# A change to a kernel

A Trainium2 kernel in raw Bass. Each change is traced through the code before it is run; then its result is given, and at the end why.

## The inputs

From the reference program:

~~~python
D_MODEL = 1024
BATCH = 1
SEQ = 512
DEPTH = 2
CHUNK = 64
HGRN_BLOCK = 16
SB_BLOCK = 128
N_EVEN = (DEPTH + 1) // 2
N_ODD = DEPTH // 2
A_HEADS = 4
A_DK = 128
A_DV = 128
A_QK = A_HEADS * A_DK
A_V = A_HEADS * A_DV
B_HEADS = 4
B_HD = 128
B_WIDTH = B_HEADS * B_HD
P_EVEN = 2 * A_QK + 2 * A_V + 3 * B_WIDTH
MIX_EVEN = A_V + B_WIDTH
C_HEADS = 8
C_DQK = 64
C_DV = 128
C_QK = C_HEADS * C_DQK
C_V = C_HEADS * C_DV
C_CONV = 4
P_ODD = 2 * C_QK + 2 * C_V + 2 * C_HEADS
FFN_DIM = 2816
FFN_CONV = 3
EPS = 1e-6
DEPTH_2 = 1
HEAD_DIM = 64
N_HEADS = D_MODEL // HEAD_DIM
N_HEADS_A = N_HEADS // 2
N_HEADS_B = N_HEADS - N_HEADS_A
DILATED_CONFIGS = ((128, 1), (512, 4), (2048, 16))
BLOCK = 128
KV_RANK = D_MODEL // 8
IDX_HEADS = 8
IDX_DIM = 64
IDX_SCALE = (IDX_HEADS * IDX_DIM) ** -0.5
TOPK_MAX = 256
D_FF = -(-8 * D_MODEL // (3 * 256)) * 256
D_IN = sum(SPLITS)
_drawn_inputs = setup_inputs
def setup_inputs(seed=0):
    out = dict(first_inputs(seed))
    for name, value in second_inputs(seed + 1).items():
        if name != "x":
            out[name + "_2"] = value
    return out
def setup_inputs(seed=0):
    import zlib
    import numpy as np
    out = dict(_drawn_inputs(seed))
    spreads = {}
    factors = {'norm_mix_g': 4.187,
     'norm_ffn_g': 4.337,
     'hgrn_norm_g': 7.382,
     'odd_conv_b': 7.48,
     'odd_norm_g': 8.0,
     'ffn_conv_b': 5.152,
     'b_ada_2': 3.361,
     'g_attn_2': 3.771,
     'kv_norm_g_2': 8.0,
     'g_ffn_2': 8.0,
     'g_final_2': 2.791}
    for name, (base, spread) in spreads.items():
        noise = np.random.default_rng([zlib.crc32(name.encode()), seed]).standard_normal(out[name].shape)
        drawn = base * np.exp(spread * noise) if base else spread * noise
        out[name] = jnp.asarray(drawn.astype(out[name].dtype))
    for name, factor in factors.items():
        out[name] = (out[name] * factor).astype(out[name].dtype)
    return out
~~~

## The kernel

This version passes the check below. Parts that the changes do not touch are left out, as marked.

~~~python
from contextlib import ExitStack
import numpy as np
import concourse.bass as bass
from concourse import mybir
F32 = mybir.dt.float32
F32R = mybir.dt.float32r
U8 = mybir.dt.uint8
ALU = mybir.AluOpType
ACT = mybir.ActivationFunctionType
ds = bass.ds
P = 128
D = 1024
T = 512
KT = D // P
NTB = T // P
FF = 2816
FT = FF // P
EPS = 1e-6
CHUNK = 1024
RAW = 2
SPL = 4
TRI = sum(T - P * i for i in range(NTB))
# ... lines 23 to 26 left out
COLS = [("ada_b", 144), ("norm_mix_g", 16), ("norm_ffn_g", 16), ("hgrn_g", 4),
        ("oconv_w", 32), ("oconv_b", 8), ("onorm_g", 8), ("fconv_w", 132), ("fconv_b", 44),
        ("final_g", 8), ("g_attn", 8), ("kv_g", 1), ("g_ffn", 8), ("g_final", 8), ("eps", 1), ("gate_b", 2)]
COL = {}
NCOL = 0
# ... lines 32 to 38 stand in the diff
          ("down2", 24, (2, 2, 2, 2))]
N0, G0 = {}, {}
NCHUNK = 0
_g = (1, 1, 1, 1)
for _name, _n, _u in PHASES:
    N0[_name], G0[_name] = NCHUNK, _g
    NCHUNK += _n
# ... lines 46 to 52 stand in the diff
BANK_I = [(0, 0), (1, 0), (2, 0), (1, 384)]
BANK_J = [(1, 384), (2, 0), (1, 0), (0, 0)]
def slopes():
    s = 2.0 ** (-8.0 * (np.arange(N_HEADS, dtype=np.float32) + 1.0) / N_HEADS)
    return [float(v) for v in s[0::2]], [float(v) for v in s[1::2]]
# ... lines 58 to 64 left out
EARLY_HEADS = 6
# ... lines 66 to 73 left out
NMASK = 11
# ... lines 75 to 87 left out
    mult = (dist >= 0) * ((dist <= 128).astype(int) + (dist % 4 == 0) + (dist % 16 == 0))
# ... lines 89 to 114 left out
def build(nc, x_in, wstream, adastream, c_in, cols_in, const_in, mask_in, gatew_in, wiw_in, wuk_in, wuv_in, out):
    with ExitStack() as ctx:
        def sem(name):
            return ctx.enter_context(nc.semaphore(name))
        def sb(name, shape, dt=F32, where=ctx):
            return where.enter_context(nc.sbuf_tensor(name, shape, dt))
# ... lines 121 to 126 left out
        cact = sb("c_act", [P, 2, D])
# ... lines 128 to 131 left out
        masks = sb("masks", [P, NMASK, P], U8)
        sqt = sb("sq_tile", [P, 2, T])
# ... lines 134 to 136 left out
        rms = sb("rms", [P, 32])
        rst = sb("rstd", [P, 32])
        work = sb("work", [P, 4, T])
        G = [ctx.enter_context(nc.psum_tensor(f"gemm{i}", [P, T], F32)) for i in range(4)]
        M = [ctx.enter_context(nc.psum_tensor(f"mix{i}", [P, T], F32)) for i in range(4)]
        normps = M[2]
        rstdps = M[3]
        def const(name, n=128, rows=P):
            return cst[0:rows, CST[name]:CST[name] + n]
        def col(name, i=0, n=1):
            return cols[:, ds(COL[name] + i, n)]
        with ExitStack() as r:
            Hhi = sb("h_hi", [P, KT, T], F32R, r)
            Hlo = sb("h_lo", [P, KT, T], F32R, r)
            Phi = sb("p_hi", [P, FT, T], F32R, r)
            Plo = sb("p_lo", [P, FT, T], F32R, r)
        with ExitStack() as r:
            sb("a_over_h", [P, 2 * KT * T], F32, r)
# ... lines 155 to 170 stand in the diff
            OE = sb("o_e", [P, 2, TRI], F32, r)
            OW = sb("o_w", [P, 2, TRI], F32, r)
            QK = sb("o_qk", [P, 8, T], F32, r)
            OG = sb("o_og", [P, 8, T], F32, r)
# ... lines 175 to 189 left out
            with ExitStack() as gates:
                GMR = sb("o_gm_hilo", [PAIR, T], F32R, gates)
                GIR = sb("o_gi_hilo", [PAIR, T], F32R, gates)
# ... lines 193 to 219 left out
        mask_loaded = sem("mask_loaded")
        c_loaded = [sem(f"c_loaded{m}") for m in range(2)]
# ... lines 222 to 230 left out
        pe_done = sem("pe_done")
        gfree = [sem(f"gemm_free{i}") for i in range(4)]
# ... lines 233 to 241 left out
        hhi_ready = sem("h_hi_tiles")
        h_ready = sem("h_tiles")
# ... lines 244 to 247 left out
        dve_step = sem("dve_step")
        act_step = sem("act_step")
        out_done = sem("out_done")
        S = {}
        def sig(name):
            if name not in S:
                S[name] = sem(name)
            return S[name]
        block = ctx.enter_context(nc.Block())
        FILL = {"even_in": 0, "even_out": 1, "ffn0": 2, "odd_in": 3, "odd_out": 4, "ffn1": 5,
                "idx_in": 6, "attn_out": 7, "ffn2": 8}
        def early(queue, k):
            queue.dma_start(ada_early[:, 2 * k:2 * k + 2, :], adastream[2 * k:2 * k + 2].rearrange("a p n -> p a n")).then_inc(ada_first[k], 16)
        @block.sync
        def _(sp):
            for m in range(2):
                sp.dma_start(X[:, 2 * m:2 * m + 2, :], x_in[:, 2 * m:2 * m + 2, :]).then_inc(x_loaded[m], 16)
            def ada(a, slot):
                sp.wait_ge(ada_used, a - ADA_SLOTS + 1)
                sp.dma_start(ada_raw[:, slot, :], adastream[ds(a, 1)].rearrange("a p n -> p (a n)")).then_inc(ada_loaded[slot], 16)
            def weights(n, slot, wait):
                if wait:
                    sp.wait_ge(w_split, n - RAW + 1)
                sp.dma_start(raw[:, slot, :], wstream[ds(n, 1)].rearrange("a p n -> p (a n)")).then_inc(raw_loaded[slot], 16)
# ... lines 272 to 292 stand in the diff
            ahead(34, 45, 25)
            first = 4 * 45 + 2 * RAW
            with sp.Fori(0, (NCHUNK - first) // 4) as b:
                for u in range(4):
                    weights(4 * b + first + u, u % RAW, True)
            for u in range((NCHUNK - first) % 4):
                weights(first + (NCHUNK - first) // 4 * 4 + u, u % RAW, True)
            for k in range(KT):
                sp.wait_ge(sig("x_normed"), KT + k + 1)
                sp.dma_start(out[:, k, :], X[:, k, :]).then_inc(out_done, 16)
            sp.wait_ge(out_done, 16 * KT)
        @block.gpsimd
        def _(pool):
            def split_at(n, it, u, wait):
                s = u % SPL
                pool.wait_ge(raw_loaded[u % RAW], 16 * (4 // RAW) * it + 16 * (u // RAW) + 16)
# ... lines 309 to 324 left out
        def _(pe):
# ... lines 326 to 329 left out
            def tile_chunk(n, s, bank, uses):
                pe.wait_ge(w_split, n + 1)
                pe.wait_ge(gfree[bank], uses)
                for k in range(KT):
                    mm = three(G[bank][:], whi[s][:, k * P:(k + 1) * P], wlo[s][:, k * P:(k + 1) * P],
                               Hhi[:, k, :], Hlo[:, k, :], k == 0, k == KT - 1)
                mm.then_inc(pe_done, 1)
            def token_body(n, s0, uses, between=None):
                for u in range(4):
                    if u and between is not None:
                        between(u)
                    s = (s0 + u) % SPL
                    pe.wait_ge(w_split, n + u + 1)
                    for j in range(NTB):
                        if u == 0:
                            pe.wait_ge(gfree[j], uses[j])
                        for kk in range(2):
                            k = 2 * u + kk
                            a, b = Hhi[:, k, j * P:(j + 1) * P], Hlo[:, k, j * P:(j + 1) * P]
                            wh, wl = whi[s][:, kk * T:(kk + 1) * T], wlo[s][:, kk * T:(kk + 1) * T]
                            pe.matmul(G[j][:], a, wh, start=(k == 0), stop=False)
                            pe.matmul(G[j][:], a, wl, start=False, stop=False)
                            mm = pe.matmul(G[j][:], b, wh, start=False, stop=(k == KT - 1))
                    mm.then_inc(pe_done, 1)
# ... lines 354 to 368 left out
            def tiles(phase, bodies, done=0, wide=2):
                if done == 0 and phase in FILL:
                    first_tiles(phase, FILL[phase], wide)
                    for u in range(wide, 4):
                        tile_chunk(N0[phase] + u, (N0[phase] + u) % SPL, u, G0[phase][u])
                    first = 1
                else:
                    first = 0
                if bodies > first:
                    with pe.Fori(first, bodies) as i:
                        for u in range(4):
                            tile_chunk(4 * i + N0[phase] + 4 * done + u, (N0[phase] + u) % SPL, u, i + G0[phase][u] + done)
# ... lines 381 to 402 left out
                    mm = pe.matmul(normps[:, c0 + j:c0 + j + 1], tile[:, j * P:(j + 1) * P], const("ones")[:, 0:1],
                                   start=first and j == 0, stop=last, skip_group_check=True)
# ... lines 405 to 420 left out
                pe.matmul(ps[:], const("ones"), tile[:], start=True, stop=True).then_inc(rstd_bc, 1)
# ... lines 422 to 432 left out
            for m in range(KT):
                pe.wait_ge(sq_ready, m + 1)
                partial_sums(0, sqt[:, m % 2, :], m == 0, m == KT - 1).then_inc(sq_added if m < KT - 1 else norm_sum, 1)
            keep_warm(WARM[1])
            bc[0] += 1
# ... lines 438 to 537 stand in the diff
            down("down0", 0)
            norm(2)
            tiles("odd_in", 2)
            pe.wait_ge(sig("gw_split"), 1)
            for k in range(KT):
                w = slice(GW * k, GW * k + GW)
# ... lines 544 to 579 left out
            def mvalues(h):
# ... lines 581 to 589 left out
                pe.matmul(M[0][0:8, :], head_row(h), work[:, 2 + h % 2, :], start=(h == 0), stop=True,
                          skip_group_check=True).then_inc(sig("mden"), 1)
# ... lines 592 to 609 left out
            def minv_spread(h):
# ... lines 611 to 618 left out
                src = GMR if h < EARLY_HEADS else GIR
# ... lines 620 to 755 left out
        def _(dve):
# ... lines 757 to 760 left out
            def ada_chunks(q, turn, us, c):
                if us[0] == 0:
                    dve.wait_ge(mod_added, q - 3)
                for u in us:
                    dve.wait_ge(ada_loaded[u], 16 * turn + 16)
                    product_sum(ada_raw[:, u, :], c, 0.0, modsum[:, u:u + 1])
                if us[-1] == 3:
                    dve.wait_ge(ada_used, 4 * q + 4)
                    dve.tensor_tensor(modv[:, ds(4 * q, 4)], modsum[:], cols[:, ds(4 * q + COL["ada_b"], 4)], ALU.add).then_inc(mod_added, 1)
            C1, C2 = cact[:, 0, :], cact[:, 1, :]
# ... lines 771 to 836 left out
            def first_low(k):
                dve.wait_ge(hhi_ready, k + 1)
                dve.tensor_tensor(Hlo[:, k, :], work[:, k % 4, :], Hhi[:, k, :].bitcast(F32), ALU.subtract).then_inc(h_ready, 1)
# ... lines 840 to 851 left out
            first_scaled(1)
            for k in range(KT):
                if k + 2 < KT:
# ... lines 855 to 892 stand in the diff
                g, hh = halves(GD, B), halves(HG[:], B)
                n = 2048 // (2 * B)
                tot_odd = g[:, :, 1, B - 1:B].broadcast_to([P, n, B])
                tot_even = g[:, :, 0, B - 1:B].broadcast_to([P, n, B])
# ... lines 897 to 916 stand in the diff
                    dve.wait_ge(sig("kp_init"), 1)
                    dve.memset(rms[:, 31:32], 0.0).then_inc(sig("lvl_qk"), 1)
                if L < 9:
# ... lines 920 to 952 stand in the diff
            def normed_x(r, g, bank=rstdps, done=False):
                if not done:
                    rms_n[0] += 1
# ... lines 956 to 974 left out
            residual_tiles("even_out", 1, 16)
# ... lines 976 to 1190 left out
            def bias(g):
# ... lines 1192 to 1250 left out
        def _(act):
# ... lines 1252 to 1254 left out
            def square(m, slot):
                act.activation(sqt[:, slot, :], X[:, ds(m, 1), :].rearrange("p a t -> p (a t)"), ACT.Square).then_inc(sq_ready, 1)
            def norm(r, fill, shift, table=None):
                nrm[0] += 1
                act.wait_ge(norm_sum, nrm[0])
                act.activation(rms[:, 0:4], normps[:, 0:4], ACT.Sqrt, bias=col("eps"), scale=1.0 / D).then_inc(rms_ready, 1)
# ... lines 1261 to 1263 left out
            def high_tiles(shift):
                for k in range(KT):
                    act.wait_ge(t_ready, scaled[0] + k + 1)
                    act.activation(Hhi[:, k, :], work[:, k % 4, :], ACT.Identity, bias=modv[:, shift + k:shift + k + 1]).then_inc(hhi_ready, 1)
                scaled[0] += KT
            act.dma_start(cact[:, 0, :], c_in[:, 0, :]).then_inc(c_loaded[0], 16)
            for m in range(2, 4):
# ... lines 1271 to 1280 stand in the diff
                if m % 2 == 0:
                    act.wait_ge(x_loaded[m // 2], 16)
                if m >= 2:
# ... lines 1284 to 1289 stand in the diff
            act.activation(rms[:, 0:4], normps[:, 0:4], ACT.Sqrt, bias=col("eps"), scale=1.0 / D).then_inc(rms_ready, 1)
            for k in range(KT):
                act.wait_ge(sig("first_gain"), k + 1)
                act.wait_ge(sig("first_scaled"), k + 1)
                if k >= 4:
                    act.wait_ge(h_ready, k - 3)
                link(act.activation(work[:, k % 4, :], XN[:, k, :], ACT.Identity, scale=acol[:, k:k + 1], bias=modv[:, k:k + 1]))
                act.activation(Hhi[:, k, :], work[:, k % 4, :], ACT.Copy).then_inc(hhi_ready, 1)
            act.wait_ge(c_loaded[1], 16)
            act.activation(cact[:, 1, :], cact[:, 1, :], ACT.Silu).then_inc(cact_ready, 1)
            def empty(c, tile, scale=1.0):
                act.wait_ge(pe_done, N0["even_in"] + c + 1)
                act.activation(PT[:, tile, :], G[c % 4][:], ACT.Copy, scale=scale).then_inc(gfree[c % 4], 1)
            for c in range(8):
                empty(c, 8 + c)
            for u in range(4):
                act.wait_ge(gfree[u], G0["even_in"][u] + 2)
            act.activation(KK[:], PT[:, 12:16, :], ACT.Sigmoid, scale=-1.0)
# ... lines 1308 to 1379 stand in the diff
                    for u in range(4):
                        act.wait_ge(gfree[u], i + G0[phase][u] + 1)
                        act.wait_ge(sq_added, 4 * i + KT * r + u - 1)
                        square(4 * i + u, u % 2)
                        if gain is not None:
                            act.wait_ge(gsq_added, 4 * i + u + 1)
                            act.activation(work[:, u % 2, :], X[:, ds(4 * i + u, 1), :].rearrange("p a t -> p (a t)"), ACT.Square,
                                           scale=cols[:, ds(4 * i + gain + u, 1)]).then_inc(gsq_ready, 1)
            squares(1, "even_out")
            norm(1, 2, 24, ACT.Gelu_apprx_tanh)
            def ffn(phase, f, taps, bias):
                with act.Fori(0, 11) as i:
                    for jj in range(2):
# ... lines 1393 to 1396 left out
                        if taps is not None:
                            act.activation(y, G[2 * jj][:], ACT.Identity, bias=cols[:, ds(j + bias, 1)],
                                           scale=cols[:, ds(j + taps + 2 * FT, 1)]).then_inc(y_ready, 1)
# ... lines 1400 to 1414 left out
            with act.Fori(0, 2) as i:
                for u in range(4):
# ... lines 1417 to 1419 left out
                    act.activation(y, G[u][:], ACT.Identity, bias=cols[:, ds(c + COL["oconv_b"], 1)],
                                   scale=cols[:, ds(c + COL["oconv_w"] + 24, 1)]).then_inc(sig("oy"), 1)
# ... lines 1422 to 1503 left out
            for h in range(8):
                bk = M if h % 2 else G
# ... lines 1506 to 1571 left out
def tile_chunks(w):
    m = w.shape[1] // 128
    return w.reshape(8, 128, m, 128).transpose(2, 1, 0, 3).reshape(m, 128, 1024)
def token_chunks(w):
    g = w.shape[1] // 512
    return w.reshape(4, 2, 128, g, 512).transpose(3, 0, 2, 1, 4).reshape(4 * g, 128, 1024)
# ... lines 1578 to 1584 left out
def prepare(i):
    w = i["even_w_in"][0]
    qa, fa, ia, ga, qb, kb, vb = [w[:, 512 * n:512 * n + 512] for n in range(7)]
    o = i["odd_w_in"][0]
# ... lines 1589 to 1595 stand in the diff
              tile_chunks(np.concatenate([qi, ki, ki, ckv, b_qa, b_ka], 1)), token_chunks(b_va), tile_chunks(b_qb),
              tile_chunks(i["w_out_2"][0]), tile_chunks(pair_tiles(i["w_gu_2"][0])), down_chunks(i["w_down_2"][0])]
    wstream = np.concatenate(chunks, 0)
    assert wstream.shape[0] == NCHUNK
    def ada(a):
        return a.T.reshape(48, 128, 1024)
# ... lines 1602 to 1639 left out
~~~

## The check

Each version is built for the chip and then run in the instruction-level simulator with its race detector on. The run must end, and the outputs must be finite and agree with the reference within bounds. A version can fail by a data race, a semaphore race, a deadlock, NaN or inf, wrong values, a read of memory that it has not written, or a refusal by the build. The simulator fills memory that was never written with NaN and refuses most reads of bytes that still belong to an earlier tile.

## Change 1, to the kernel above

~~~diff
--- before.py
+++ after.py
@@ -32,7 +32,7 @@
 for _name, _n in COLS:
     COL[_name] = NCOL
     NCOL += _n
-PHASES = [("even_in", 28, (7, 7, 7, 7)), ("even_out", 8, (2, 2, 2, 2)), ("ffn0", 44, (11, 11, 11, 11)),
+PHASES = [("even_in", 28, (9, 9, 5, 5)), ("even_out", 8, (2, 2, 2, 2)), ("ffn0", 44, (11, 11, 11, 11)),
           ("down0", 24, (2, 2, 2, 2)), ("odd_in", 24, (4, 4, 4, 4)), ("odd_out", 8, (2, 2, 2, 2)),
           ("ffn1", 44, (11, 11, 11, 11)), ("down1", 24, (2, 2, 2, 2)), ("idx_in", 6, (2, 2, 1, 1)),
           ("attn_in", 16, (5, 5, 3, 3)), ("attn_out", 8, (2, 2, 2, 2)), ("ffn2", 44, (11, 11, 11, 11)),
@@ -46,7 +46,7 @@
     _g = tuple(a + b for a, b in zip(_g, _u))
 ADA_EARLY = 16
 ADA_SLOTS = 4
-WARM = (2, 4, 4, 8)
+WARM = (2, 4, 4, 14)
 DOWN = (8, 8, 6)
 OFF_I = [0, 512, 1024, 896]
 OFF_J = [896, 1024, 512, 0]
@@ -155,16 +155,28 @@
             ada_early = sb("a_early", [P, ADA_EARLY, CHUNK], F32, r)
             XN = sb("x_over_rms", [P, KT, T], F32, r)
         with ExitStack() as r:
-            E1 = sb("e_e1", [P, 2, TRI], F32, r)
-            PP = sb("e_pp", [P, 2, TRI], F32, r)
-            AO = sb("e_aoff", [P, 4, 768], F32, r)
-            QP = sb("e_qp", [P, 4, T], F32, r)
-            KP = sb("e_kp", [P, 4, T], F32, r)
+            sb("e_over_h", [P, 2 * KT * T], F32, r)
+            QKPT = sb("e_qkp", [P, 8, T], F32, r)
+            QP, KP = QKPT[:, 0:4, :], QKPT[:, 4:8, :]
             AD = sb("e_adiag", [P, 4, T], F32, r)
             KK = sb("e_k", [P, 4, T], F32, r)
             PT = sb("e_pt", [P, 20, T], F32, r)
             VT = sb("e_vt", [P, 2, NTB, T], F32, r)
             HG = work
+            QKP = QKPT[:].rearrange("p a t -> p (a t)")
+            E1 = [QKP[:, TRI * i:TRI * i + TRI] for i in range(3)]
+            PP = [work[:].rearrange("p a t -> p (a t)")[:, 0:TRI], PT[:, 12:16, :].rearrange("p a t -> p (a t)")[:, 0:TRI]]
+            AO8 = PT[:, 12:14, :].rearrange("p a (b t) -> p (a b) t", b=2)
+            AO9 = KK
+            HDIAG = KK
+            SETS = [(G[2], G[3], M[3][:, 0:256]), (M[0], M[1], M[2][:, 0:256]), (G[0], G[1], M[3][:, 256:512]),
+                    (G[2], G[3], M[3][:, 0:256])]
+            def stick_bank(h, i):
+                w = T - P * i
+                b, o = ((0, 0), (1, 0), (2, 0), (1, 384))[i]
+                return SETS[h][b][:, o:o + w]
+            def stick_parts(h):
+                return [(slice(512 * b, min(512 * b + 512, TRI)), SETS[h][b][:, 0:512 if b < 2 else 256]) for b in range(3)]
         with ExitStack() as r:
             sb("o_over_h", [P, 2 * KT * T], F32, r)
             NUM = ada_raw[:].rearrange("p s (a t) -> p (s a) t", t=T)
@@ -272,21 +284,30 @@
             early(sp, 0)
             for n in range(RAW):
                 weights(n, n, False)
+            early(sp, 1)
             early(sp, 2)
             for n in range(RAW, 2 * RAW):
                 weights(n, n % RAW, True)
-            early(sp, 5)
-            early(sp, 7)
+                early(sp, n + 1)
+            for k in range(5, KT):
+                early(sp, k)
             def ahead(begin, end, group):
                 with sp.Fori(begin, end) as b:
                     for u in range(4):
                         weights(4 * b + 2 * RAW + u, u % RAW, True)
                         if group is not None:
                             ada(4 * b + 4 * (group - begin) + u, u % ADA_SLOTS)
-            ahead(0, 3, 4)
-            ahead(3, 4, None)
-            ahead(4, 7, 7)
-            ahead(7, 9, None)
+            ahead(0, 2, 4)
+            ahead(2, 3, None)
+            ahead(3, 4, 6)
+            ahead(4, 5, None)
+            ahead(5, 7, 7)
+            for u in range(2):
+                weights(32 + u, u % RAW, True)
+                ada(36 + 2 * u, (36 + 2 * u) % ADA_SLOTS)
+                ada(37 + 2 * u, (37 + 2 * u) % ADA_SLOTS)
+            for u in range(2, 8):
+                weights(32 + u, u % RAW, True)
             ahead(9, 24, 10)
             ahead(24, 34, None)
             sp.wait_ge(h_ready, KT * 5)
@@ -438,100 +459,152 @@
             bcast(rstdps, bc[0])
             keep_warm(WARM[2])
             def stick_z(h):
-                bk = G if h % 2 == 0 else M
                 if h == 0:
-                    for u in range(4):
+                    for u in (2, 3):
                         pe.wait_ge(gfree[u], G0["even_out"][u])
+                    pe.wait_ge(sig("lvl_copied"), 26)
                 if h == 1:
                     pe.wait_ge(sig("hgrn_y"), 4)
-                if h >= 2:
-                    pe.wait_ge(sig("stick_evict"), h - 1)
-                for i in range(NTB):
-                    mm = pe.matmul(bk[i][:, 0:T - P * i], PT[:, 4 + h, i * P:(i + 1) * P], PT[:, h, i * P:T],
-                                   start=True, stop=True)
+                if h == 3:
+                    pe.wait_ge(sig("stick_evict"), 1)
+                for u in range(2):
+                    pe.wait_ge(gfree[u], G0["even_in"][u] + (6 + h if h < 2 else 9))
+                def product(f, i):
+                    return pe.matmul(stick_bank(f, i), PT[:, 4 + f, i * P:(i + 1) * P], PT[:, f, i * P:T],
+                                     start=not (i == 3 or (f == 2 and i == 2)), stop=True, skip_group_check=True)
+                for i in (0, 1, 3, 2) if h < 2 else (0, 1, 3):
+                    mm = product(h, i)
+                if h == 2:
+                    pe.wait_ge(sig("stick_evict"), 1)
+                    pe.wait_ge(gfree[1], G0["even_in"][1] + 9)
+                    product(3, 2)
+                    mm = product(2, 2)
                 mm.then_inc(sig("stick_z"), 1)
-            def stick_r(h):
-                bk = G if h % 2 == 0 else M
+            def stick_r(h, tiles_, done):
                 pe.wait_ge(sig("stick_p"), h + 1)
-                for i in range(NTB):
+                for i in tiles_:
                     w = T - P * i
-                    mm = pe.matmul(bk[i][:, 0:w], const("neg_incl"), PP[:, h % 2, OFF_I[i]:OFF_I[i] + w],
+                    bk = stick_bank(h, i)
+                    mm = pe.matmul(bk, const("neg_incl"), PP[h % 2][:, OFF_I[i]:OFF_I[i] + w],
                                    start=False, stop=True, skip_group_check=True)
                     for j in range(i + 1, NTB):
                         wj = T - P * j
-                        mm = pe.matmul(bk[i][:, w - wj:w], const("neg_ones"), PP[:, h % 2, OFF_I[j]:OFF_I[j] + wj],
+                        mm = pe.matmul(bk[:, w - wj:w], const("neg_ones"), PP[h % 2][:, OFF_I[j]:OFF_I[j] + wj],
                                        start=False, stop=True, skip_group_check=True)
-                mm.then_inc(sig("stick_r"), 1)
+                if done:
+                    mm.then_inc(sig(done), 1)
             def stick_o(h):
-                bk = G if h % 2 == 0 else M
                 pe.wait_ge(sig("stick_a"), h + 1)
+                bk = SETS[h][0]
                 for i in range(NTB):
                     w = T - P * i
-                    mm = pe.matmul(bk[0][:, i * P:T], VT[:, 1, i, h * P:(h + 1) * P], E1[:, h % 2, OFF_I[i]:OFF_I[i] + w],
+                    mm = pe.matmul(bk[:, i * P:T], VT[:, 1, i, h * P:(h + 1) * P], E1[h % 3][:, OFF_I[i]:OFF_I[i] + w],
                                    start=(i == 0), stop=(i == NTB - 1))
                 mm.then_inc(sig("stick_o"), 1)
+            def odd_halves(ap, B):
+                return ap.rearrange("p (n two b) -> p n two b", two=2, b=B)[:, :, 1, :]
             def level(L):
-                bk = M
                 pe.wait_ge(sig("lvl_qk"), L + 1)
+                if 1 <= L < 8:
+                    B = 2 ** (L - 1)
+                    for e in range(2):
+                        pe.wait_ge(sig("lvl_copied"), e + 1 if L == 1 else 4 + 2 * (L - 2) + e + 1)
+                        for h in (2 * e, 2 * e + 1):
+                            for i in range(NTB):
+                                o = 256 * (h % 2) + 64 * i
+                                mm = pe.matmul(M[e][:, o:o + 64].rearrange("p (n b) -> p n b", b=B), KP[:, h, i * P:(i + 1) * P],
+                                               odd_halves(QP[:, h, i * P:(i + 1) * P], B), start=True, stop=True)
+                        mm.then_inc(sig("lvl_mm"), 1)
+                    return
                 for h in range(4):
-                    if L >= 1:
-                        pe.wait_ge(sig("lvl_copied"), 4 * (L - 1) + h + 1)
-                    q, k = (PT[:, 8 + h, :], KK[:, h, :]) if L == 0 else (QP[:, h, :], KP[:, h, :])
-                    if L < 8:
+                    if L == 8 and h < 2:
+                        pe.wait_ge(sig("lvl_copied"), 17 + h)
+                    if L == 9:
+                        pe.wait_ge(sig("lvl_copied"), 18 + h + 1)
+                    if L == 0:
                         for i in range(NTB):
-                            mm = pe.matmul(bk[h][:, i * P:(i + 1) * P], k[:, i * P:(i + 1) * P], q[:, i * P:(i + 1) * P], start=True, stop=True)
+                            mm = pe.matmul(M[h][:, i * P:(i + 1) * P], KK[:, h, i * P:(i + 1) * P], PT[:, 8 + h, i * P:(i + 1) * P], start=True, stop=True)
                     elif L == 8:
                         for i in range(2):
-                            mm = pe.matmul(bk[h][:, i * P:(i + 1) * P], k[:, 2 * i * P:(2 * i + 1) * P],
-                                           q[:, (2 * i + 1) * P:(2 * i + 2) * P], start=True, stop=True)
+                            mm = pe.matmul(M[h][:, i * P:(i + 1) * P], KP[:, h, 2 * i * P:(2 * i + 1) * P],
+                                           QP[:, h, (2 * i + 1) * P:(2 * i + 2) * P], start=True, stop=True)
                     else:
                         for i in range(2):
-                            mm = pe.matmul(bk[h][:, i * 256:(i + 1) * 256], k[:, i * P:(i + 1) * P], q[:, 256:512], start=True, stop=True)
+                            mm = pe.matmul(M[h][:, i * 256:(i + 1) * 256], KP[:, h, i * P:(i + 1) * P], QP[:, h, 256:512], start=True, stop=True)
                     mm.then_inc(sig("lvl_mm"), 1)
-            tiles("even_in", 3, wide=4)
-            for c in range(12, 20):
-                tile_chunk(N0["even_in"] + c, c % SPL, c % 4, G0["even_in"][c % 4] + c // 4)
-                if c % 2 == 1:
-                    level((c - 13) // 2)
-            for i in range(2):
-                token_body(N0["even_in"] + 20 + 4 * i, N0["even_in"] + 20, [g + 5 + i for g in G0["even_in"]],
-                           between=lambda u: level(4 + 2 * i) if u == 2 else None)
-                level(5 + 2 * i)
-            level(8)
-            stick_z(0)
-            level(9)
-            for h in range(4):
-                pe.wait_ge(sig("lvl_copied"), 36 + h + 1)
+            def scan_out(h):
+                pe.wait_ge(sig("lvl_copied"), 22 + h + 1)
+                if h == 3:
+                    pe.wait_ge(sig("hgrn_copied"), 1)
                 v = [VT[:, 0, i, h * P:(h + 1) * P] for i in range(NTB)]
-                o = M[h]
-                pe.matmul(o[:, 256:512], v[0], AO[:, h, 256:512], start=True, stop=False)
-                pe.matmul(o[:, 256:512], v[1], AO[:, h, 512:768], start=False, stop=False)
-                pe.matmul(o[:, 128:256], v[0], AO[:, h, 0:128], start=False, stop=False, skip_group_check=True)
-                pe.matmul(o[:, 384:512], v[2], AO[:, h, 128:256], start=False, stop=False, skip_group_check=True)
+                o = M[h % 3]
+                pe.matmul(o[:, 256:512], v[0], AO9[:, h, 0:256], start=True, stop=False)
+                pe.matmul(o[:, 256:512], v[1], AO9[:, h, 256:512], start=False, stop=False)
+                pe.matmul(o[:, 128:256], v[0], AO8[:, h, 0:128], start=False, stop=False, skip_group_check=True)
+                pe.matmul(o[:, 384:512], v[2], AO8[:, h, 128:256], start=False, stop=False, skip_group_check=True)
                 for i in range(NTB):
                     mm = pe.matmul(o[:, i * P:(i + 1) * P], v[i], AD[:, h, i * P:(i + 1) * P], start=False, stop=(i == 3), skip_group_check=(i < 3))
                 mm.then_inc(sig("hgrn_o"), 1)
-            for h in range(4):
+            def scan_squares(h):
                 pe.wait_ge(sig("hgrn_sq"), h + 1)
                 if h == 0:
-                    pe.wait_ge(sig("hgrn_copied"), 1)
+                    pe.wait_ge(sig("hgrn_copied"), 2)
                 for j in range(NTB):
-                    mm = pe.matmul(M[0][:, 4 * h + j:4 * h + j + 1], sqt[:, h % 2, j * P:(j + 1) * P], const("ones")[:, 0:1], start=True, stop=True)
+                    mm = pe.matmul(M[1][:, 4 * h + j:4 * h + j + 1], sqt[:, h % 2, j * P:(j + 1) * P], const("ones")[:, 0:1], start=True, stop=True)
                 mm.then_inc(sig("hgrn_ss"), 1)
-            stick_r(0)
+            def scan_spread(h):
+                pe.wait_ge(sig("hgrn_diag"), h + 1)
+                if h == 0:
+                    pe.wait_ge(sig("hgrn_copied"), 4)
+                if h == 3:
+                    pe.wait_ge(sig("hgrn_y"), 1)
+                pe.matmul(M[h % 3][:], const("ones"), HDIAG[:, h, :], start=True, stop=True).then_inc(sig("hgrn_bc"), 1)
+            def head_chunk(c):
+                n = N0["even_in"] + 20 + c
+                tile_chunk(n, n % SPL, c % 2, G0["even_in"][c % 2] + 5 + c // 2)
+            tiles("even_in", 2, wide=4)
+            token_body(N0["even_in"] + 8, N0["even_in"] + 8, [g + 2 for g in G0["even_in"]],
+                       between=lambda u: level(u - 2) if u >= 2 else None)
+            for c in range(12, 16):
+                tile_chunk(N0["even_in"] + c, c % SPL, c % 4, G0["even_in"][c % 4] + 3)
+                level(c - 10)
+            token_body(N0["even_in"] + 16, N0["even_in"] + 16, [g + 4 for g in G0["even_in"]],
+                       between=lambda u: level(5 + u))
+            level(9)
+            head_chunk(0)
+            head_chunk(1)
+            scan_out(0)
+            scan_out(1)
+            head_chunk(2)
+            stick_z(0)
+            scan_squares(0)
+            scan_squares(1)
+            scan_out(2)
+            scan_out(3)
+            head_chunk(3)
+            scan_squares(2)
+            scan_squares(3)
+            head_chunk(4)
+            stick_r(0, range(NTB), "stick_r")
             for h in range(4):
-                pe.wait_ge(sig("hgrn_diag"), h + 1)
-                for j in range(NTB):
-                    mm = pe.matmul(M[h][:, j * P:(j + 1) * P], const("ones"), work[:, h, j * P:(j + 1) * P], start=True, stop=True)
-                mm.then_inc(sig("hgrn_bc"), 1)
+                scan_spread(h)
+            head_chunk(5)
             stick_o(0)
+            head_chunk(6)
             stick_z(1)
+            head_chunk(7)
             stick_z(2)
-            for h in range(1, 4):
-                stick_r(h)
-                stick_o(h)
-                if h == 1:
-                    stick_z(3)
+            stick_z(3)
+            stick_r(1, range(NTB), "stick_r")
+            stick_r(2, (0, 1, 3), "stick_r")
+            stick_o(1)
+            pe.wait_ge(sig("stick_p"), 4)
+            stick_r(2, (2,), None)
+            stick_r(3, (2,), "stick_rest")
+            stick_r(3, (0, 1, 3), "stick_r")
+            stick_o(2)
+            stick_o(3)
+            pe.wait_ge(h_ready, KT * FILL["even_out"] + 7)
             tiles("even_out", 2)
             norm(1)
             tiles("ffn0", 11)
@@ -855,38 +928,40 @@
                     first_modulation(k + 2)
                     first_scaled(k + 2)
                 first_low(k)
-            with dve.Fori(0, 3) as i:
-                ada_chunks(i + 4, i, range(4), C1)
+            def early_ada(q, half):
+                ada_chunks(q, q - 4, range(2 * half, 2 * half + 2), C1)
+            early_ada(4, 0)
+            early_ada(4, 1)
+            early_ada(5, 0)
             dve.wait_ge(mask_loaded, 16)
             dve.wait_ge(cact_ready, 2)
             def stick_p(h):
-                bk = G if h % 2 == 0 else M
                 dve.wait_ge(sig("stick_l"), h + 1)
                 if h >= 2:
                     dve.wait_ge(sig("stick_r"), h - 1)
-                for i in range(NTB):
-                    w = T - P * i
-                    o = slice(OFF_I[i], OFF_I[i] + w)
-                    ins = dve.scalar_tensor_tensor(out=PP[:, h % 2, o], in0=bk[i][:, 0:w], scalar=0.0, in1=E1[:, h % 2, o],
+                for b, (part, bank) in enumerate(stick_parts(h)):
+                    if h == 2 and b == 2:
+                        dve.wait_ge(sig("stick_abs"), 1)
+                    ins = dve.scalar_tensor_tensor(out=PP[h % 2][:, part], in0=bank, scalar=0.0, in1=E1[h % 3][:, part],
                                                    op0=ALU.max, op1=ALU.add)
                 link(ins)
                 for i in range(NTB):
                     o = slice(OFF_I[i], OFF_I[i] + P)
-                    ins = dve.tensor_tensor(PP[:, h % 2, o], PP[:, h % 2, o], const("after"), ALU.mult)
+                    ins = dve.tensor_tensor(PP[h % 2][:, o], PP[h % 2][:, o], const("after"), ALU.mult)
                 ins.then_inc(sig("stick_p"), 1)
             def stick_mask(h):
                 dve.wait_ge(sig("stick_exp"), h + 1)
                 for i in range(NTB):
-                    ins = dve.copy_predicated(E1[:, h % 2, OFF_I[i]:OFF_I[i] + P], masks[:, 9, :], const("zero"))
+                    ins = dve.copy_predicated(E1[h % 3][:, OFF_I[i]:OFF_I[i] + P], masks[:, 9, :], const("zero"))
                 ins.then_inc(sig("stick_a"), 1)
-            dve.wait_ge(sig("gates_ready"), 1)
-            GD = PT[:, 12:16, :]
-            QA = PT[:, 8:12, :]
             for h in range(4):
                 ins = dve.memset(AD[:, h, :], 0.0)
             dve.memset(HG[:, 0:2, :], 1.0)
             dve.memset(HG[:, 2:4, :], 1.0)
-            link(dve.tensor_tensor(QP[:], QA, GD, ALU.mult))
+            dve.wait_ge(sig("gates_ready"), 1)
+            GD = PT[:, 12:16, :]
+            QA = PT[:, 8:12, :]
+            link(dve.tensor_tensor(QP, QA, GD, ALU.mult))
             def halves(ap, B):
                 return ap.rearrange("p h t -> p (h t)").rearrange("p (n two b) -> p n two b", two=2, b=B)
             def update(B):
@@ -897,20 +972,26 @@
                 link(dve.tensor_tensor(hh[:, :, 0, :], hh[:, :, 0, :], tot_odd, ALU.mult))
                 link(dve.tensor_tensor(g[:, :, 1, :], g[:, :, 1, :], tot_even, ALU.mult))
             def copies(L):
-                bk = M
-                m = 7 if L == 0 else L - 1
-                for h in range(4):
-                    dve.wait_ge(sig("lvl_mm"), 4 * L + h + 1)
-                    if L:
-                        dve.wait_ge(sig("lvl_copied"), 4 * L + h)
-                    dve.copy_predicated(AD[:, h, :].rearrange("p (a t) -> p a t", a=4),
-                                        masks[:, m:m + 1, :].broadcast_to([P, 4, P]),
-                                        bk[h][:].rearrange("p (a t) -> p a t", a=4)).then_inc(sig("lvl_copied"), 1)
+                if L == 0:
+                    for h in range(4):
+                        dve.wait_ge(sig("lvl_mm"), h + 1)
+                        dve.copy_predicated(AD[:, h, :].rearrange("p (a t) -> p a t", a=4),
+                                            masks[:, 7:8, :].broadcast_to([P, 4, P]),
+                                            M[h][:].rearrange("p (a t) -> p a t", a=4)).then_inc(sig("lvl_copied"), 1)
+                    return
+                B = 2 ** (L - 1)
+                for e in range(2):
+                    dve.wait_ge(sig("lvl_mm"), 4 + 2 * (L - 1) + e + 1)
+                    dve.wait_ge(sig("lvl_copied"), 4 + 2 * (L - 1) + e)
+                    out_ap = AD[:, 2 * e:2 * e + 2, :].rearrange("p h (a n two b) -> p (h a) n two b", a=4, two=2, b=B)[:, :, :, 1, :]
+                    mask = masks[:, L - 1:L, :].rearrange("p o (n two b) -> p o n two b", two=2, b=B)[:, :, :, 1, :]
+                    dve.copy_predicated(out_ap, mask.broadcast_to([P, 8, 64 // B, B]),
+                                        M[e][:].rearrange("p (a n b) -> p a n b", a=8, b=B)).then_inc(sig("lvl_copied"), 1)
             for L in range(1, 10):
                 B = 2 ** (L - 1)
                 if L > 1:
-                    dve.wait_ge(sig("lvl_mm"), 4 * L)
-                    q, k = halves(QP[:], B), halves(KP[:], B)
+                    dve.wait_ge(sig("lvl_mm"), 4 + 2 * (L - 1) if L < 9 else 22)
+                    q, k = halves(QP, B), halves(KP, B)
                     dve.tensor_tensor(q[:, :, 1, :], halves(QA, B)[:, :, 1, :], halves(GD, B)[:, :, 1, :], ALU.mult)
                     dve.tensor_tensor(k[:, :, 0, :], halves(KK[:], B)[:, :, 0, :], halves(HG[:], B)[:, :, 0, :], ALU.mult).then_inc(sig("lvl_qk"), 1)
                 else:
@@ -920,33 +1001,48 @@
                     update(B)
                 if L - 1 < 8:
                     copies(L - 1)
-                if L <= 6:
-                    ada_chunks(7 + (L - 1) // 2, 3 + (L - 1) // 2, range(2 * ((L - 1) % 2), 2 * ((L - 1) % 2) + 2), C1)
+                if L == 2:
+                    early_ada(5, 1)
+            early_ada(6, 0)
+            early_ada(6, 1)
             stick_p(0)
             dve.wait_ge(sig("hgrn_rms"), 1)
             link(dve.reciprocal(rst[:, 0:16], rms[:, 0:16]))
             for h in range(4):
                 for j in range(NTB):
-                    ins = dve.tensor_scalar(work[:, h, j * P:(j + 1) * P], const("ident"), rst[:, 4 * h + j:4 * h + j + 1], None, ALU.mult)
+                    ins = dve.tensor_scalar(HDIAG[:, h, j * P:(j + 1) * P], const("ident"), rst[:, 4 * h + j:4 * h + j + 1], None, ALU.mult)
                 ins.then_inc(sig("hgrn_diag"), 1)
+            early_ada(7, 0)
             for h in range(4):
                 dve.wait_ge(sig("hgrn_bc"), h + 1)
-                dve.scalar_tensor_tensor(out=PT[:, 8 + h, :], in0=PT[:, 8 + h, :], scalar=col("hgrn_g", h), in1=M[h][:],
+                dve.scalar_tensor_tensor(out=PT[:, 8 + h, :], in0=PT[:, 8 + h, :], scalar=col("hgrn_g", h), in1=M[h % 3][:],
                                          op0=ALU.mult, op1=ALU.mult).then_inc(sig("hgrn_y"), 1)
+            stick_mask(0)
             dve.wait_ge(sig("hgrn_y"), 4)
             for h in range(4):
                 dve.tensor_tensor(PT[:, 8 + h, :], PT[:, 8 + h, :], PT[:, 16 + h, :], ALU.mult).then_inc(sig("mix_out"), 1)
-            stick_mask(0)
+            early_ada(7, 1)
             stick_p(1)
+            early_ada(8, 0)
+            def stick_low(k, src):
+                dve.wait_ge(hhi_ready, KT * 1 + k + 1)
+                dve.tensor_tensor(Hlo[:, k, :], src, Hhi[:, k, :].bitcast(F32), ALU.subtract).then_inc(h_ready, 1)
             stick_p(2)
+            stick_p(3)
             stick_mask(1)
-            stick_p(3)
+            stick_low(0, PT[:, 8, :])
+            stick_low(1, PT[:, 9, :])
             stick_mask(2)
+            stick_low(2, PT[:, 10, :])
+            stick_low(3, PT[:, 11, :])
+            stick_low(4, PT[:, 0, :])
+            stick_low(5, SETS[1][0][:])
             stick_mask(3)
-            for k in range(KT):
-                dve.wait_ge(hhi_ready, KT * 1 + k + 1)
-                src = PT[:, 8 + k, :] if k < 4 else PT[:, k - 4, :]
-                dve.tensor_tensor(Hlo[:, k, :], src, Hhi[:, k, :].bitcast(F32), ALU.subtract).then_inc(h_ready, 1)
+            stick_low(6, SETS[2][0][:])
+            early_ada(8, 1)
+            stick_low(7, SETS[3][0][:])
+            early_ada(9, 0)
+            early_ada(9, 1)
             def split_out(h):
                 dve.wait_ge(hhi_ready, KT * 4 + h + 1)
                 dve.tensor_tensor(Hlo[:, h, :], work[:, h % 4, :], Hhi[:, h, :].bitcast(F32), ALU.subtract).then_inc(h_ready, 1)
@@ -1271,10 +1367,6 @@
                 act.dma_start(X[:, 2 * m:2 * m + 2, :], x_in[:, 2 * m:2 * m + 2, :]).then_inc(x_loaded[m], 16)
             act.dma_start(cst[:], const_in[:, 0:CST["dist"]]).then_inc(const_in_sem, 16)
             act.dma_start(cols[:], cols_in).then_inc(cols_loaded, 16)
-            for k in (1, 3, 4, 6):
-                early(act, k)
-            act.dma_start(masks[:].rearrange("p m f -> p (m f)"), mask_in).then_inc(mask_loaded, 16)
-            act.dma_start(cact[:, 1, :], c_in[:, 1, :]).then_inc(c_loaded[1], 16)
             act.wait_ge(c_loaded[0], 16)
             act.activation(cact[:, 0, :], cact[:, 0, :], ACT.Silu).then_inc(cact_ready, 1)
             for m in range(KT):
@@ -1284,6 +1376,8 @@
                     act.wait_ge(sq_added, m - 1)
                 square(m, m % 2)
             act.preload_act_table(ACT.Sqrt)
+            act.dma_start(masks[:].rearrange("p m f -> p (m f)"), mask_in).then_inc(mask_loaded, 16)
+            act.dma_start(cact[:, 1, :], c_in[:, 1, :]).then_inc(c_loaded[1], 16)
             act.wait_ge(cols_loaded, 16)
             nrm[0] += 1
             act.wait_ge(norm_sum, nrm[0])
@@ -1308,72 +1402,99 @@
             act.activation(PT[:, 12:16, :], PT[:, 12:16, :], ACT.Sigmoid).then_inc(sig("gates_ready"), 1)
             act.wait_ge(sig("gates_ready"), 1)
             act.activation(rms[:, 30:31], cols[:, 0:1], ACT.Copy).then_inc(sig("lvl_qk"), 1)
-            act.activation(KP[:], KK[:], ACT.Copy).then_inc(sig("kp_init"), 1)
-            for c in range(8, 12):
-                empty(c, 8 + c)
-            for c in range(12, 20):
-                empty(c, c - 12, scale=float(P) ** -0.5 if c < 16 else 1.0)
-            for u in range(4):
-                act.wait_ge(gfree[u], G0["even_in"][u] + 3)
-            link(act.activation(PT[:, 16:20, :], PT[:, 16:20, :], ACT.Silu))
-            with act.Fori(0, 2) as i:
-                act.wait_ge(pe_done, 4 * i + N0["even_in"] + 24)
+            act.activation(KP, KK[:], ACT.Copy).then_inc(sig("kp_init"), 1)
+            def tokens(i, c):
+                act.wait_ge(pe_done, N0["even_in"] + c)
                 for j in range(4):
-                    act.activation(VT[:, ds(i, 1), j, :].rearrange("p a t -> p (a t)"), G[j][:], ACT.Copy).then_inc(gfree[j], 1)
+                    act.activation(VT[:, i, j, :], G[j][:], ACT.Copy).then_inc(gfree[j], 1)
+            def head_tile(c):
+                act.wait_ge(pe_done, N0["even_in"] + 20 + c + 1)
+                act.activation(PT[:, c // 2 + 4 * (c % 2), :], G[c % 2][:], ACT.Copy, scale=1.0 if c % 2 else float(P) ** -0.5).then_inc(gfree[c % 2], 1)
             def stick_soft(h):
-                bk = G if h % 2 == 0 else M
                 act.wait_ge(sig("stick_z"), h + 1)
-                if h >= 2:
-                    act.wait_ge(sig("stick_o"), h - 1)
-                for i in range(NTB):
-                    w = T - P * i
-                    ins = act.activation(E1[:, h % 2, OFF_I[i]:OFF_I[i] + w], bk[i][:, 0:w], ACT.Abs)
+                if h == 3:
+                    act.wait_ge(sig("stick_o"), 1)
+                for b in (2, 0, 1):
+                    part, bank = stick_parts(h)[b]
+                    ins = act.activation(E1[h % 3][:, part], bank, ACT.Abs)
+                    if h == 3 and b == 2:
+                        ins.then_inc(sig("stick_abs"), 1)
                 link(ins)
-                link(act.activation(E1[:, h % 2, :], E1[:, h % 2, :], ACT.Exp, scale=-1.0))
-                act.activation(E1[:, h % 2, :], E1[:, h % 2, :], ACT.Ln, bias=1.0).then_inc(sig("stick_l"), 1)
+                link(act.activation(E1[h % 3], E1[h % 3], ACT.Exp, scale=-1.0))
+                act.activation(E1[h % 3], E1[h % 3], ACT.Ln, bias=1.0).then_inc(sig("stick_l"), 1)
             def stick_weights(h):
-                bk = G if h % 2 == 0 else M
                 act.wait_ge(sig("stick_r"), h + 1)
-                for i in range(NTB):
-                    w = T - P * i
-                    ins = act.activation(E1[:, h % 2, OFF_I[i]:OFF_I[i] + w], bk[i][:, 0:w], ACT.Exp)
+                for b, (part, bank) in enumerate(stick_parts(h)):
+                    if h >= 2 and b == 2:
+                        act.wait_ge(sig("stick_rest"), 1)
+                    ins = act.activation(E1[h % 3][:, part], bank, ACT.Exp)
                 ins.then_inc(sig("stick_exp"), 1)
-                act.wait_ge(sig("stick_o"), h + 1)
-                act.activation(PT[:, h, :], bk[0][:], ACT.Copy).then_inc(sig("stick_evict"), 1)
             def between_blocks(L):
+                if L == 8:
+                    act.wait_ge(sig("lvl_copied"), 18)
+                    act.wait_ge(sig("lvl_qk"), 10)
                 for h in range(4):
-                    act.wait_ge(sig("lvl_mm"), 4 * L + h + 1)
-                    if L == 8 and h == 0:
-                        act.wait_ge(sig("lvl_copied"), 32)
-                    n, o = (256, 0) if L == 8 else (512, 256)
-                    act.activation(AO[:, h, o:o + n], M[h][:, 0:n], ACT.Copy).then_inc(sig("lvl_copied"), 1)
-            between_blocks(8)
-            act.preload_act_table_set("natural_log_exp_and_others")
-            stick_soft(0)
-            between_blocks(9)
-            for h in range(4):
+                    act.wait_ge(sig("lvl_mm"), (18 if L == 8 else 22) + h + 1)
+                    if L == 8:
+                        act.activation(AO8[:, h, :], M[h][:, 0:256], ACT.Copy).then_inc(sig("lvl_copied"), 1)
+                    else:
+                        act.activation(AO9[:, h, :], M[h][:], ACT.Copy).then_inc(sig("lvl_copied"), 1)
+            def scan_copy(h):
                 act.wait_ge(sig("hgrn_o"), h + 1)
                 if h >= 2:
                     act.wait_ge(sig("hgrn_ss"), h - 1)
-                act.activation(sqt[:, h % 2, :], M[h][:], ACT.Square).then_inc(sig("hgrn_sq"), 1)
-                act.activation(PT[:, 8 + h, :], M[h][:], ACT.Copy).then_inc(sig("hgrn_copied"), 1)
+                act.activation(sqt[:, h % 2, :], M[h % 3][:], ACT.Square).then_inc(sig("hgrn_sq"), 1)
+                act.activation(PT[:, 8 + h, :], M[h % 3][:], ACT.Copy).then_inc(sig("hgrn_copied"), 1)
+            tokens(0, 12)
+            for c in range(12, 16):
+                empty(c, c + 4)
+            for u in range(4):
+                act.wait_ge(gfree[u], G0["even_in"][u] + 4)
+            link(act.activation(PT[:, 16:20, :], PT[:, 16:20, :], ACT.Silu))
+            tokens(1, 20)
+            between_blocks(8)
+            between_blocks(9)
+            act.preload_act_table_set("natural_log_exp_and_others")
+            head_tile(0)
+            head_tile(1)
+            scan_copy(0)
+            scan_copy(1)
+            head_tile(2)
+            stick_soft(0)
+            scan_copy(2)
+            scan_copy(3)
+            head_tile(3)
             act.wait_ge(sig("hgrn_ss"), 4)
-            act.activation(rms[:, 0:16], M[0][:, 0:16], ACT.Sqrt, bias=col("eps"), scale=1.0 / P).then_inc(sig("hgrn_rms"), 1)
+            act.activation(rms[:, 0:16], M[1][:, 0:16], ACT.Sqrt, bias=col("eps"), scale=1.0 / P).then_inc(sig("hgrn_rms"), 1)
             act.preload_act_table_set("natural_log_exp_and_others")
+            head_tile(4)
             stick_weights(0)
+            head_tile(5)
+            act.wait_ge(sig("stick_o"), 1)
+            act.activation(PT[:, 0, :], SETS[0][0][:], ACT.Copy).then_inc(sig("stick_evict"), 1)
+            head_tile(6)
             stick_soft(1)
+            head_tile(7)
+            def stick_high(k, src):
+                act.activation(Hhi[:, k, :], src, ACT.Copy).then_inc(hhi_ready, 1)
             stick_soft(2)
+            stick_soft(3)
             stick_weights(1)
-            stick_soft(3)
+            act.wait_ge(sig("mix_out"), 4)
+            stick_high(0, PT[:, 8, :])
+            stick_high(1, PT[:, 9, :])
             stick_weights(2)
+            stick_high(2, PT[:, 10, :])
+            stick_high(3, PT[:, 11, :])
+            act.wait_ge(sig("stick_evict"), 1)
+            stick_high(4, PT[:, 0, :])
+            act.wait_ge(sig("stick_o"), 2)
+            stick_high(5, SETS[1][0][:])
             stick_weights(3)
-            for k in range(KT):
-                if k < 4:
-                    act.wait_ge(sig("mix_out"), k + 1)
-                elif k == 4:
-                    act.wait_ge(sig("stick_evict"), 4)
-                src = PT[:, 8 + k, :] if k < 4 else PT[:, k - 4, :]
-                act.activation(Hhi[:, k, :], src, ACT.Copy).then_inc(hhi_ready, 1)
+            act.wait_ge(sig("stick_o"), 3)
+            stick_high(6, SETS[2][0][:])
+            act.wait_ge(sig("stick_o"), 4)
+            stick_high(7, SETS[3][0][:])
             def squares(r, phase, gain=None):
                 act.preload_act_table(ACT.Sqrt)
                 with act.Fori(0, 2) as i:
@@ -1589,7 +1710,8 @@
     b = i["w_in_2"][0]
     b_qa, b_ka, b_va, b_qb = [b[:, 512 * n:512 * n + 512] for n in range(4)]
     ckv, qi, ki, wi = b[:, 2048:2176], b[:, 2176:2688], b[:, 2688:2752], b[:, 2752:2760]
-    chunks = [tile_chunks(np.concatenate([qa, fa, ga, qb, kb], 1)), token_chunks(np.concatenate([ia, vb], 1)),
+    heads = [a[:, 128 * h:128 * h + 128] for h in range(4) for a in (qb, kb)]
+    chunks = [tile_chunks(np.concatenate([qa, fa], 1)), token_chunks(ia), tile_chunks(ga), token_chunks(vb), tile_chunks(np.concatenate(heads, 1)),
               tile_chunks(i["even_w_out"][0]), tile_chunks(pair_tiles(i["ffn_w_in"][0])), down_chunks(i["ffn_w_out"][0]),
               tile_chunks(o[:, 0:1024]), token_chunks(o[:, 1024:2048]), tile_chunks(o[:, 2048:3072]),
               tile_chunks(i["odd_w_out"][0]), tile_chunks(pair_tiles(i["ffn_w_in"][1])), down_chunks(i["ffn_w_out"][1]),
~~~

### Trace

1. The hunks.
 - PHASES: even_in bank uses become (9,9,5,5).
 - WARM[3] goes from 8 to 14.
 - Buffers: E1, PP, AO8, AO9, HDIAG become views of QKPT, work, PT and KK; SETS maps the stick heads onto G and M halves.
 - SP: order of the early ada, ada and weight loads.
 - PE: stick_z/r/o, half-width levels, scan_out on M[h%3], head_chunk on banks 0 and 1.
 - DVE: ada groups spread out, compact copies, stick_low interleaved.
 - ACT: tokens, head_tile, scan_copy, stick_high; the masks and c DMAs move.
 - prepare: chunk order.

2. Do the bank counts match? Chunks 0-7 use each bank twice, token 8-11 once, 12-15 once, token 16-19 once, and head chunks 20-27 give banks 0 and 1 four each. That is (9,9,5,5), sum 28. G0 starts at 1. `head_chunk(c)` waits for 1+5+c//2: c=0 waits 6 (5 evictions plus the base), c=7 waits 9, met by head_tile(5). The stream order qa,fa / ia / ga / vb / q,k pairs matches, and head_tile writes q to PT[h] and k to PT[4+h].

3. Overlay. The old E1, PP and AO were 2560+2560+3072 = 8192 floats, and `e_over_h` is 2*8*512 = 8192, so QKPT starts where QP did. Three E1 views take 3840 of 4096. PP[1] takes 1280 of 2048 in PT[12:16]. AO8 is [P,4,256] in PT[12:14].

4. Are AO8 and AO9 overwritten while still gate data? ACT waits `lvl_copied` 18 and `lvl_qk` 10. lvl_qk is 1 from ACT, 2 at L=1 and 10 at L=9, where DVE has made its last GD and KK reads; `if L < 9` stops update. PE level 9 reads only QP and KP. Closed.

5. Level counts. lvl_mm is 4 after L0, 18 after L7, 22 after L8, 26 after L9, and lvl_copied follows the same numbers. L=1, e=1 waits copied 2, which frees M[1]. L=2, e=0 waits 5, the copy of L1 e=0. L=8, h=1 waits 18. M[2] and M[3] at L=8 were freed by copied 4, passed at level 2. DVE at L=2 waits mm 6, at L=8 mm 18, at L=9 mm 22. ACT starts its increments only past 18, so DVE and ACT increments do not mix.

6. Compact shapes, B=1: the rhs is 64 odd columns, the output M[e] at 256*(h%2)+64*i, and eight blocks fill 512. The copy takes AD as [P,8,64,1], the mask broadcast to the same, and M as "(a n b)". At B=64 it is [P,8,1,64]. Every pattern has three free dims. Stale KP odd halves are finite, and masked out or overwritten by a later level.

7. Scan banks. scan_out(3) reuses M[0] after `hgrn_copied` 1. scan_squares use M[1] after hgrn_copied 2. scan_spread(0) on M[0] waits copied 4, and spread(3) waits hgrn_y 1. In scan_out the start at 256:512 clears the whole bank, so 128:256, 384:512 and 0:128 overwrite first and then add. KK as HDIAG is written after hgrn_rms, which follows all PE scans.

8. M[3] is shared by heads 2 and 3. Does one start destroy the other's bits? `product(3, 2)` has start True on 0:256, then `product(2, 2)` has start False on 256:512: bits clear, so it overwrites. No later start touches M[3] before both are read, so stick_r accumulates on both, as the Trainium skill's page on PSUM describes for two groups with disjoint columns. Head 0's data there is gone: PE waits stick_evict 1, after stick_weights(0). In G[3], i=3 without start follows i=1 with start.

9. Collisions in M[3], since the PSUM page forbids two engines in one bank and quadrant even on disjoint columns. ACT abs for head 3 reads 0:256; DVE stick_p(2) reads 256:512 only after `stick_abs`. Abs goes b=2 first, and soft(2) came earlier on ACT. PE writes M[3] again only after stick_p 4. ACT exp on b=2 waits `stick_rest`, after the last PE write there. stick_r(3,(0,1,3)) is on G[2], G[3]. Another pair is DVE p(1) on M[0..2] with ACT soft(2) on G[0], G[1], M[3], which are disjoint.

10. Buffer turns. soft(3) rewrites E1[0] after stick_o 1. p(2) rewrites PP[0] (work) after stick_r 1, p(3) PP[1] after stick_r 2. p(1) writes PT[12:] after hgrn_rms, so AO8 is read. p(0) over HG follows the last DVE read of it.

11. Cycle in the stick part? PE runs z1, chunk 7, z2, z3, r1, r2, o1. z3 needs only stick_evict 1. ACT soft(1), chunk 7's eviction, soft(2), soft(3) need no p. DVE p(1), p(2), p(3) then release r1, r2 and the rest. o1 needs mask(1), directly after p(3). ACT high(0), high(1) precede weights(2); DVE low(5) needs o1, and o2 needs mask(2), placed earlier. No loop.

12. SP stream. Weights go 4-31, 32-39, 40 on; ada goes 16-23, 24-27, 28-35, 36-39, 40 on, none missing. Slots need the chunk four back. ada 26 needs ada_used 23, from early_ada(5,1) after L=2, which needs PE only to chunk 10 while weights to 18 are out. ada 28 needs 25, after level 9, with chunks to 24 issued. ada 32 needs 29, early_ada(7,0), requiring PE to chunk 23; chunk 28 is issued. ada 34 needs 31, after mix_out. ada 38 needs 35, after stick_low(6), which needs only chunks to 27. The pool's split wait is left out; with SPL=4 slots the needed pe_done values stay behind PE in each case.

13. Does product_sum write scratch that now meets scan_copy's sqt? Its body is left out. The startup runs squares into sqt beside DVE's ada work, and levels kept HG in work, but that does not settle it; no printed line shows a clash.

14. Early memsets of AD and HG, moved ahead of gates_ready: DVE waits cact_ready 2, which ACT issues after its last Hhi copy, and DVE's own wait for `ada_used` 20 in early_ada(4,1) covers first_low(7). The work reads are over. DVE consumes ada_early in printed order before this.

15. Handover to even_out. stick_high(0) follows head_tile(7), so pe_done is 28 and H is free. PE waits h_ready 15, so low(6) has left G[0]; weights(2) has left G[1]. With wide=2, G[2] is written by chunk 2 only after the k=7 tile, h_ready 16, when low(7) is done. ACT writes VT[0] and VT[1] before their readers on PE.

16. Weighing. The riskiest access is the shared M[3]; the `stick_abs`, `stick_rest` and stick_p 4 waits close it. Residual doubt is in left-out bodies (product_sum, first_tiles, keep_warm). No fault followed from the printed lines; the forecast is a pass.

Verdict before the run: it passes the check (chance of passing: 82 in 100).

### Result

The version passed the check. It also gave the right result on a Trainium2 chip.

## Why change 1 passed

A near version failed with a data race:

~~~text
PsumBankConflict: PSUM bank conflict (core 0): DVE READ(mix3) and the earlier Activation READ(mix3) both use PSUM bank 7, partitions 0-31, and nothing orders them: the earlier instruction is Activation instruction #106 and engine DVE is only synchronized with Activation instructions through #103.
Prior Instruction I-8417 : ACT Activation out=[dt.float32@e_qkp_set+1024:[[4096, 128], [1, 256]]] in=[dt.float32@mix3_set+256:[[512, 128], [1, 256]], 0, 1, 0] func=ActivationFunctionType.Abs  update:S[act_step]++1
[cut]
~~~

From that version to this one (the hunks that bear on the fault; one other is left out):

~~~diff
--- before.py
+++ after.py
@@ -170,6 +170,6 @@
             AO9 = KK
             HDIAG = KK
-            SETS = [(G[2], G[3], M[3][:, 0:256]), (M[0], M[1], M[2][:, 0:256]), (G[2], G[3], M[3][:, 0:256]),
-                    (G[0], G[1], M[3][:, 256:512])]
+            SETS = [(G[2], G[3], M[3][:, 0:256]), (M[0], M[1], M[2][:, 0:256]), (G[0], G[1], M[3][:, 256:512]),
+                    (G[2], G[3], M[3][:, 0:256])]
             def stick_bank(h, i):
                 w = T - P * i
@@ -466,17 +466,18 @@
                 if h == 1:
                     pe.wait_ge(sig("hgrn_y"), 4)
+                if h == 3:
+                    pe.wait_ge(sig("stick_evict"), 1)
+                for u in range(2):
+                    pe.wait_ge(gfree[u], G0["even_in"][u] + (6 + h if h < 2 else 9))
+                def product(f, i):
+                    return pe.matmul(stick_bank(f, i), PT[:, 4 + f, i * P:(i + 1) * P], PT[:, f, i * P:T],
+                                     start=not (i == 3 or (f == 2 and i == 2)), stop=True, skip_group_check=True)
+                for i in (0, 1, 3, 2) if h < 2 else (0, 1, 3):
+                    mm = product(h, i)
                 if h == 2:
                     pe.wait_ge(sig("stick_evict"), 1)
-                for u in range(2):
-                    pe.wait_ge(gfree[u], G0["even_in"][u] + 6 + h)
-                def product(f, i):
-                    return pe.matmul(stick_bank(f, i), PT[:, 4 + f, i * P:(i + 1) * P], PT[:, f, i * P:T],
-                                     start=not (i == 3 or (f == 3 and i == 2)), stop=True, skip_group_check=True)
-                for i in (0, 1, 3, 2) if h < 3 else (0, 1, 3):
-                    mm = product(h, i)
-                if h == 2:
-                    for u in range(2):
-                        pe.wait_ge(gfree[u], G0["even_in"][u] + 9)
-                    mm = product(3, 2)
+                    pe.wait_ge(gfree[1], G0["even_in"][1] + 9)
+                    product(3, 2)
+                    mm = product(2, 2)
                 mm.then_inc(sig("stick_z"), 1)
             def stick_r(h, tiles_, done):
@@ -938,5 +940,7 @@
                 if h >= 2:
                     dve.wait_ge(sig("stick_r"), h - 1)
-                for part, bank in stick_parts(h):
+                for b, (part, bank) in enumerate(stick_parts(h)):
+                    if h == 2 and b == 2:
+                        dve.wait_ge(sig("stick_abs"), 1)
                     ins = dve.scalar_tensor_tensor(out=PP[h % 2][:, part], in0=bank, scalar=0.0, in1=E1[h % 3][:, part],
                                                    op0=ALU.max, op1=ALU.add)
@@ -1411,6 +1415,9 @@
                 if h == 3:
                     act.wait_ge(sig("stick_o"), 1)
-                for part, bank in stick_parts(h):
+                for b in (2, 0, 1):
+                    part, bank = stick_parts(h)[b]
                     ins = act.activation(E1[h % 3][:, part], bank, ACT.Abs)
+                    if h == 3 and b == 2:
+                        ins.then_inc(sig("stick_abs"), 1)
                 link(ins)
                 link(act.activation(E1[h % 3], E1[h % 3], ACT.Exp, scale=-1.0))
~~~

The tightest place is PSUM bank `M[3]`: `SETS` gives heads 2 and 3 disjoint columns of it, while ACT starts head 3 as DVE still works on head 2. The PSUM skill page states the deciding rule: two engines in one bank and quadrant collide even on disjoint columns, and two reads count.

The near version shows it. Its ACT instruction reads `mix3_set+256` for 256 columns with `Abs` and writes `e_qkp_set+1024`. That is part 2 of `E1[0]`, hence `stick_soft(3)`, since `SETS[3]` there held `M[3][:, 256:512]`. The message does not print the DVE instruction; it is likely the head 2 read in `stick_p(2)`, on `M[3][:, 0:256]`. Nothing ordered them.

Here `for b in (2, 0, 1):` makes ACT read the shared bank first and signal `stick_abs`. DVE runs `dve.wait_ge(sig("stick_abs"), 1)` before part 2 of head 2. Later, `pe.wait_ge(sig("stick_p"), 4)` keeps PE out of `M[3]` until both DVE reads are done, and `stick_rest` keeps ACT's `Exp` out until PE is done. No cycle arises, because `stick_soft(3)` needs `stick_o` 1 and head 3's products, not `stick_p(2)`.

The trace in hindsight. The forecast was right. Step 9 decided it: it named the head 3 `Abs` against `stick_p(2)` and the `stick_abs` wait, which is the near version's pair. Step 8 closed the accumulation bits of the same bank.

Step 11 has one false phrase: "z3 needs only stick_evict 1". It also waits on `gfree` of banks 0 and 1 at `G0["even_in"][u] + 9`, that is 10; this adds no cycle.

Step 7 is wrong about one region of `scan_out`: columns 384:512 lie inside 256:512, which the matmul with `start=True` has already written, so the `v[2]` matmul there adds at once. Only 128:256 and 0:128 are overwritten first by a matmul without start. The sums are right either way.

Step 13's doubt about the unprinted `product_sum`, step 12's pool waits and step 15's `first_tiles` rested on left-out lines. The pass shows no fault there in the simulator, and the chip result was right in its run.

To carry over. When a change packs two work items into halves of one PSUM bank, list every engine access to the whole bank, reads included, and find the wait ordering each pair of different engines. Disjoint columns do not separate them.
